# A change to a kernel

A Trainium2 kernel in raw Bass. Each change is traced through the code before it is run; then its result is given, and at the end why.

## The inputs

From the reference program:

~~~python
D_MODEL = 1024
BATCH = 1
SEQ = 256
DEPTH = 1
N_META = 16
BLOCK = 128
LEAD_PAD = BLOCK - N_META
SB_HEAD_DIM = 64
SB_WIDTH = D_MODEL // 2
SB_HEADS = SB_WIDTH // SB_HEAD_DIM
HG_HEAD_DIM = 128
HG_WIDTH = D_MODEL - SB_WIDTH
HG_HEADS = HG_WIDTH // HG_HEAD_DIM
MIX_WIDTH = SB_WIDTH + HG_WIDTH
IN_SPLITS = [SB_WIDTH, SB_WIDTH, SB_WIDTH, HG_WIDTH, HG_WIDTH, HG_WIDTH, HG_WIDTH]
IN_PROJ_WIDTH = sum(IN_SPLITS)
N_GROUPS = 4
EXPERTS_PER_GROUP = 8
N_EXPERTS = N_GROUPS * EXPERTS_PER_GROUP
TOP_K_IN_GROUP = 2
EXPERT_FF = D_MODEL // 2
MOE_BLOCK = 128
EPS = 1e-6
DEPTH_2 = 2
N_MEM = 256
HEAD_DIM = 64
MAIN_W = 3 * D_MODEL // 4
N_HEADS = MAIN_W // HEAD_DIM
MEM_HEADS = 4
MEM_W = D_MODEL - MAIN_W
MEM_HEAD_DIM = MEM_W // MEM_HEADS
MIX_W = MAIN_W + MEM_W
NSA_KV_HEADS = 1
NSA_KV_W = NSA_KV_HEADS * HEAD_DIM
CMP_LEN = 32
CMP_STRIDE = 16
CMP_HIDDEN = 4 * HEAD_DIM
SLC_BLOCK = 64
SLC_TOPK = 16
WINDOW = 512
NSA_Q_CHUNK = 64
FORCE_SCORE = 1.0e4
MOBA_BLOCK = 256
def setup_inputs(seed=0):
    out = dict(first_inputs(seed))
    for name, value in second_inputs(seed + 1).items():
        if name != "x":
            out[name + "_2"] = value
    return out
def setup_inputs(seed=0):
    import zlib
    import numpy as np
    out = dict(_drawn_inputs(seed))
    spreads = {}
    factors = {'hg_gain': 3.282,
     'g_ffn': 2.777,
     'b_router_group': 7.214,
     'b_router_expert': 6.059,
     'g_final': 2.701,
     'a_cmp_pe_k_2': 8.0,
     'a_cmp_w1_k_2': 3.085,
     'a_cmp_w2_k_2': 3.262,
     'a_cmp_pe_v_2': 6.098,
     'a_w_mem_kv_2': 2.828,
     'b_w_mem_kv_2': 2.88,
     'ffn_conv_b_2': 8.0}
    for name, (base, spread) in spreads.items():
        noise = np.random.default_rng([zlib.crc32(name.encode()), seed]).standard_normal(out[name].shape)
        drawn = base * np.exp(spread * noise) if base else spread * noise
        out[name] = jnp.asarray(drawn.astype(out[name].dtype))
    for name, factor in factors.items():
        out[name] = (out[name] * factor).astype(out[name].dtype)
    return out
~~~

## The kernel

This version passes the check below. Parts that the changes do not touch are left out, as marked.

~~~python
from contextlib import ExitStack
import concourse.bass as bass
import numpy as np
from concourse import mybir
F32 = mybir.dt.float32
BF16 = mybir.dt.bfloat16
U8 = mybir.dt.uint8
I32 = mybir.dt.int32
ALU = mybir.AluOpType
ACT = mybir.ActivationFunctionType
AX = mybir.AxisListType
P = 128
T = 256
TB = T // P
D = 1024
KT = D // P
META = 16
S1 = META + T
UNIT = 4096
RING = 6
HALF = 512
# ... lines 22 to 28 left out
MEM = 256
# ... lines 30 to 32 left out
N_CMP = (T - CMP_LEN) // CMP_STRIDE + 1
CMP_PAD = 16
BUCKETS, MAX_DIST = 32, 128
# ... lines 36 to 41 stand in the diff
DUO_UNITS = ("gate", "up", "gate", "up", "down", "down")
PASSES = T // SLOTS
ALPHA = 4.0 ** 0.25
# ... lines 45 to 49 left out
LOGITS = 6
# ... lines 51 to 57 left out
PACK_ROWS = 116
CONV_ROWS = 3 * FFT
LAYER_PACK = {"ln1_g": (CONV_ROWS, 8), "ln1_b": (CONV_ROWS + 8, 8), "ln2_g": (CONV_ROWS + 16, 8), "ln2_b": (CONV_ROWS + 24, 8)}
LAYER_ROWS = CONV_ROWS + 32
def bucket_table():
    def rows(dist):
        n = np.maximum(dist, 0)
        half = BUCKETS // 2
        nf = np.maximum(n, 1).astype(np.float32)
        large = half + (np.log(nf / half) / np.float32(np.log(MAX_DIST / half)) * (BUCKETS - half)).astype(np.int32)
        bucket = np.where(n < half, n, np.minimum(large, BUCKETS - 1))
        out = np.zeros((BUCKETS + 1, len(dist)), np.float32)
        out[bucket, np.arange(len(dist))] = dist >= 0
        out[BUCKETS] = dist < 0
        return out
    return np.concatenate([rows(T - 1 - np.arange(DIST_REV)), rows(np.arange(DIST_FWD) - FWD_ZERO)], 1)
def ring_units():
    order = [("w_in", c) for c in (4, 3, 0, 1, 2)] + [("scratch", 0), ("w_in", 5), ("w_in", 6), ("w_out", 0), ("w_out", 1)]
    first = {"moe": len(order)}
    order += [(f"{w}{u // 2 % 2 if u < 4 else u % 2}", e) for e in range(DUOS) for u, w in enumerate(DUO_UNITS) if e != 1 or u >= 2]
    first["second"] = len(order)
    order += [("mem", 0), ("mem_kv_a", 0), ("a_in", 0), ("a_in", 1), ("a_in", 2), ("cmp_k", 0)]
# ... lines 80 to 88 stand in the diff
    return order, first
class Jobs:
    def __init__(self, banks):
        self.jobs, self.at, self.banks = [], {}, banks
    def add(self, name, engine, n):
        self.at[name] = len(self.jobs)
        self.jobs += [engine] * n
    def add_part(self, name, i, engine):
        self.at[name, i] = len(self.jobs)
        self.jobs.append(engine)
    def number(self, name, i=0):
        return self.at[name, i] if (name, i) in self.at else self.at[name] + i
    def bank(self, name, i=0):
        return self.number(name, i) % self.banks
# ... lines 103 to 116 left out
def between(name, tb):
    return {("xTa", 1): [("mem_a", 1)], ("xTf0", 0): [("mem_b", 2)], ("xTf0", 1): [("mem_b", 3)]}.get((name, tb), [])
# ... lines 119 to 126 left out
    for what, i in first_block_order():
# ... lines 128 to 136 left out
        for what, part in beside(i):
            j.add_part(what, part, emptier(what, part))
    for what, part in last_rows():
        j.add_part(what, part, emptier(what, part))
    def add_normed(name):
        for tb in range(TB):
# ... lines 143 to 178 left out
    for layer in range(2):
# ... lines 180 to 188 left out
def build(nc, x, meta_tokens, lb_logits, g_mix, w_in, sb_gain, hg_gain, w_out, g_ffn, w_router_group,
# ... lines 190 to 194 left out
    units, first_unit = ring_units()
    jobs = plan_jobs()
    att = attention_units()
    with ExitStack() as ctx:
        def sb(name, shape, dt=F32):
            return ctx.enter_context(nc.sbuf_tensor(name, shape, dt))
        def sem(name):
            return ctx.enter_context(nc.semaphore(name))
        bank = [ctx.enter_context(nc.psum_tensor(f"bank{i}", [P, HALF], F32)) for i in range(8)]
        ring = sb("ring", [P, RING, UNIT])
        X = sb("X", [P, TB, D])
        R = sb("R", [P, TB, D])
        wide_rows = sb("wide_rows", [P, KT * S1 + 2 * D])
        XT = wide_rows[:, 0:KT * S1].rearrange("p (k t) -> p k t", t=S1)
        rowvec = wide_rows[:, KT * S1:].rearrange("p (a d) -> p a d", d=D)
        mem_kv = sb("mem_kv", [P, 4, 2, MEM])
# ... lines 211 to 213 left out
        zeros = sb("zeros", [P, HALF], BF16)
        level_mask = sb("level_mask", [P, 8, P], U8)
        level_maskf = sb("level_maskf", [P, P])
        cols = sb("cols", [P, PACK_ROWS + 2 * LAYER_ROWS])
# ... lines 218 to 226 left out
        def view(at, n, *dims):
            v = arena[:, at:at + n]
            if len(dims) == 2:
                return v.rearrange("p (a b) -> p a b", b=dims[1])
            if len(dims) == 3:
                return v.rearrange("p (a b c) -> p a b c", b=dims[1], c=dims[2])
            return v
        used = [0]
        def take(n, *dims):
            used[0] += n
            assert used[0] <= ARENA, used
            return view(used[0] - n, n, *dims)
# ... lines 239 to 279 left out
        dist_out = arena[0:HEADS, at_hgi + 1000:at_hgi + 1000 + DIST_REV + DIST_FWD]
        used[0] = 0
# ... lines 282 to 291 stand in the diff
        gact = [take(HALF) for _ in range(2)]
        hid = [take(HALF) for _ in range(2)]
        turned_sb = [take(HALF) for _ in range(2)]
# ... lines 295 to 298 left out
        used[0] = late
# ... lines 300 to 311 left out
        pc = view(at_k + 2 * T, 2 * HEADS * 32, 2, HEADS * 32)
        hidT = view(at_k + 2 * T + 768, 4 * 32, 4, 32)
        kz = view(at_k + 2 * T + 896, 2 * CMP_PAD, 2, CMP_PAD)
# ... lines 315 to 320 stand in the diff
        expanded = sem("expanded")
        spare_in = [sem(f"spare_in{i}") for i in range(2)]
        landed = [sem(f"landed{i}") for i in range(RING)]
# ... lines 324 to 347 left out
        moe = {k: sem(f"moe_{k}") for k in ("picks", "gathered", "taken", "gate_up", "silu", "hidden", "turned",
                                            "turned_copied", "down", "row", "extra_known", "gated", "combined")}
        ov = {k: sem(f"over_{k}") for k in ("picks", "loaded", "gathered", "taken", "up", "silu", "hidden", "turned",
                                            "turned_copied", "down", "row", "gated", "done")}
        ov_places, ov_saved, ov_back = sem("over_places"), sem("over_saved"), sem("over_back")
# ... lines 353 to 359 stand in the diff
        ln_done, normed = sem("ln_done"), sem("normed")
        mask_ready = sem("mask_ready")
        conv1 = {ph: sem(f"{ph}_conv1") for ph in ("ffn0", "ffn1")}
# ... lines 363 to 365 left out
        at_l, at_m, at_x, at_e, at_r, at_p, at_t, at_tc, at_o, at_oc = (
# ... lines 367 to 375 left out
        w_at = {}
# ... lines 377 to 382 left out
        def use_count(n):
            return sum(arrivals(m) for m in range(n % RING, n + 1, RING))
        emptied = {"A": emptied_a, "V": emptied_v}
        def to_fill(pe, name, i=0):
            n = jobs.number(name, i)
            if n >= jobs.banks:
                engine, count = jobs.emptied(n - jobs.banks)
                pe.wait_ge(emptied[engine], count)
            return bank[n % jobs.banks]
        def filled(engine, name, i=0):
# ... lines 393 to 395 left out
        def wait_emptied(engine, name, i=0):
            who, count = jobs.emptied(jobs.number(name, i))
            engine.wait_ge(emptied[who], count)
# ... lines 399 to 402 left out
        def chained(engine, semaphore):
            count = [0]
            def step(instruction):
                count[0] += 1
                instruction.then_inc(semaphore, 1)
                engine.wait_ge(semaphore, count[0])
            return step
        def width(u):
            _, kind, _, tb, _ = att[u]
# ... lines 412 to 422 left out
        def sm(at, n):
            return small[:, at:at + n]
        def quad_pick(tb, i):
# ... lines 426 to 431 stand in the diff
        def _(sp):
# ... lines 433 to 462 left out
            def wait_read(n):
                what, c = units[n]
                if what == "scratch":
                    sp.wait_ge(wT_used, 2 * SB_HEADS)
                elif (what, c) == ("mem", 0):
                    return
                elif (what, c) in last_job:
                    sp.wait_ge(job_done, jobs.number(*last_job[what, c]) + 1)
                elif what[:-1] in ("gate", "up"):
                    sp.wait_ge(moe["gate_up"], 2 * c + int(what[-1]) + 1)
                elif what[:-1] == "down":
                    sp.wait_ge(moe["down"], 2 * c + int(what[-1]) + 1)
# ... lines 475 to 481 stand in the diff
                    return
                if n >= RING:
                    wait_read(n - RING)
                if what == "mem":
                    sp.dma_start(mem_rows, mem_2[0].rearrange("(b p) d -> p b d", p=P)).then_inc(landed[n % RING], 16)
                    return
                if what[:-1] == "ffn_in":
                    w = ffn_w_in_2[int(what[-1])].rearrange("(k p) (h n) -> p k h n", p=P, h=2)
                    dst = ring[:, n % RING, :].rearrange("p (k h n) -> p k h n", h=2, n=256)
                    for h in range(2):
                        sp.dma_start(dst[:, :, h, :], w[:, :, h, c * 256:(c + 1) * 256]).then_inc(landed[n % RING], 16)
                    return
                elif what[:-1] == "ffn_out":
                    rows = slice(c * 4 * P, min((c + 1) * 4 * P, D_FF))
# ... lines 496 to 502 left out
                sp.dma_start(dst, src).then_inc(landed[n % RING], 16)
# ... lines 504 to 535 left out
            base = first_unit["moe"]
# ... lines 537 to 539 left out
            for u in range(2):
                for r in range(2):
                    _, src = expert_half(DUO_UNITS[u], 0, base, slice(2, 4))
# ... lines 543 to 579 left out
        def _(pe):
            def transposes(name, i, pairs):
                out_bank = to_fill(pe, name, i)
                for (rows, at, n), src in pairs:
                    last = pe.transpose(out_bank[0:rows, at:at + n], src, ident[0:n, 0:n])
                last.then_inc(job_done, 1)
            def product(dst, pairs):
                for k, (lhsT, rhs) in enumerate(pairs):
                    last = pe.matmul(dst, lhsT, rhs, start=k == 0, stop=k == len(pairs) - 1)
                return last
# ... lines 590 to 596 left out
            def normed_to_cols(name, ahead, rows=X, ready=normed, awake=(0, 0, 0), at=(5, 5, 5)):
                for tb in range(TB):
                    keep_awake(awake[tb], at[tb])
                    pe.wait_ge(ready, ahead + tb + 1)
                    for j in range(2):
                        transposes(*((name + "_last", 0) if (tb, j) == (1, 1) else (name, 2 * tb + j)), [((P, r * P, P), rows[:, tb, (4 * j + r) * P:(4 * j + r + 1) * P]) for r in range(4)])
                    for what, part in between(name, tb):
                        mem_product(what, part)
                keep_awake(awake[2], at[2])
                for j in range(3):
                    wait_emptied(pe, name, j)
                wait_emptied(pe, name + "_last")
# ... lines 609 to 639 left out
            def mem_product(name, part):
                if (name, part) == ("mem_a", 0):
                    wait_emptied(pe, "memT", 3)
                w = wait_weights(pe, ("mem_kv" + name[-2:], 0)).rearrange("p (k n) -> p k n", n=HALF)
                b = to_fill(pe, name, part)
                m = part % 2
                if part < 2:
                    pairs = [(w[:, k, m * P:(m + 1) * P], memT[:, k, :]) for k in range(KT)]
                else:
                    pairs = [(memT[:, k, m * P:(m + 1) * P], w[:, k, MEM:2 * MEM]) for k in range(KT)]
                product(b[:, 0:MEM], pairs).then_inc(job_done, 1)
# ... lines 651 to 834 left out
            def rows_from(name, keys, lhs):
                for tb in range(TB):
                    for n, key in enumerate(keys):
                        w = wait_weights(pe, key).rearrange("p (k n) -> p k n", n=HALF)
                        b = to_fill(pe, name, 2 * tb + n)
                        product(b[:, :], [(lhs[:, k, tb * P:(tb + 1) * P], w[:, k, :]) for k in range(KT)]).then_inc(job_done, 1)
# ... lines 841 to 845 left out
            product(b[:, 0:EXPERTS], [(tri[:, :], sel[0])])
            product(b[:, EXPERTS:2 * EXPERTS], [(everyone, sel[0]), (tri[:, :], sel[1])])
# ... lines 848 to 870 stand in the diff
                    dst = bank[2 + k // 4][:, (k % 4) * P:(k % 4 + 1) * P]
                    last = product(dst, [(R[:, tb, k * P:(k + 1) * P], quad_pick(tb, i)) for tb in range(TB)])
# ... lines 873 to 907 left out
            def weights_of(e, u):
                slot = ring[:, duo_at(e, u) % RING, :]
                return by_expert([slot[:, r * half_unit:(r + 1) * half_unit] for r in range(2)], u)
# ... lines 911 to 1118 left out
            def tiles(name, job, w_of_tiles):
# ... lines 1120 to 1146 left out
            for kv in range(2):
                b = to_fill(pe, "cmp_hT", kv)
                rows = slice(32 * kv, 32 * kv + N_CMP)
# ... lines 1150 to 1178 left out
            for name, i in (("cmp_l", 0), ("cmp_l", 1), ("a_qm", 0), ("mem_b", 1), ("cmp_pT", 0), ("cmp_pT", 1)):
                wait_emptied(pe, name, i)
# ... lines 1181 to 1220 stand in the diff
            for j in range(3):
                tiles("b_k", j, [kv_cols((2 * j + r) * P, P) for r in range(2)])
            for i, (tb, at, n) in enumerate([(tb, at, n) for at, n in ((768, 256), (1024, 512)) for tb in range(TB)]):
                b = to_fill(pe, "b_v", i)
                product(b[:, 0:n], [(XT[:, k, tb * P:(tb + 1) * P], kv_cols(at, n)(k)) for k in range(KT)]).then_inc(job_done, 1)
# ... lines 1226 to 1232 left out
                wait_emptied(pe, "b_q", j)
            wait_emptied(pe, "b_qm")
# ... lines 1235 to 1242 stand in the diff
            def empty(name, i, *moves):
                b = filled(act, name, i)
# ... lines 1245 to 1260 left out
            act.activation(junk, X[:, 0, :], ACT.Square, accum_out=sm(0, 1)).then_inc(sq_ready, 1)
            step(act.activation(view(at_lev + D, D)[0:META, :], meta, ACT.Square, accum_out=small[0:META, 2:3]))
            act.wait_ge(stat_ready, 1)
            act.activation(small[0:META, 5:6], small[0:META, 2:3], ACT.Sqrt, scale=1.0 / D, bias=small[0:META, 15:16]).then_inc(sq_ready, 1)
# ... lines 1265 to 1331 left out
            def columns(name, tb, j, scale_of):
                b = filled(act, name, j)
                for r in range(4):
                    k = 4 * j + r
                    last = act.activation(XT[:, k, tb * P:(tb + 1) * P], b[:, r * P:(r + 1) * P], ACT.Copy, scale=scale_of(k))
                last.then_inc(emptied_a, 1)
# ... lines 1338 to 1396 left out
            def turned(e):
                return act.activation(turned_sb[e % 2], bank[e % 2][:, :], ACT.Copy)
# ... lines 1399 to 1483 left out
            def attend(layer):
                mine = [u for u, key in enumerate(att) if key[0] == layer]
                def exps(u):
                    act.wait_ge(at_x, u + 1)
                    w = width(u)
                    for seg in range(2):
                        last = act.activation(logit[u % LOGITS][:, seg, 0:w], logit[u % LOGITS][:, seg, 0:w], ACT.Exp,
                                              bias=sm(540 + 8 * (u % LOGITS) + seg, 1), accum_out=sm(542 + 8 * (u % LOGITS) + seg, 1))
                    last.then_inc(at_e, 1)
                def trans(u):
# ... lines 1494 to 1497 left out
                    act.activation(pT[u % 2][:, 0:n], bank[4 + u % 2][:, 0:n], ACT.Copy).then_inc(at_tc, 1)
# ... lines 1499 to 1508 left out
            def ffn(layer):
# ... lines 1510 to 1533 stand in the diff
            norm_root(1)
            empty_ln("xTb", 0, 2)
# ... lines 1536 to 1548 left out
        def _(dve):
            step = chained(dve, dve_step)
            tt, ts, stt = dve.tensor_tensor, dve.tensor_scalar, dve.scalar_tensor_tensor
            def emptied_self():
                dve.wait_ge(emptied_v, emptied_self.count)
# ... lines 1554 to 1982 left out
            def attend(layer):
                mine = [u for u, key in enumerate(att) if key[0] == layer]
                def biased(u):
                    _, kind, pair, tb, h = att[u]
# ... lines 1987 to 1989 left out
                    done = halves_by(u)
# ... lines 1991 to 2006 left out
                def row_scale(u):
                    _, kind, pair, tb, h = att[u]
# ... lines 2009 to 2015 left out
                def outputs(u):
                    g, _ = group_of(u)
                    if groups[g][-1] != u:
                        return
                    _, kind, pair, _, _ = att[u]
                    dve.wait_ge(at_o, u + 1)
                    k = (PAIRS if kind == "mem" else 0) + pair
                    dve.tensor_copy(mixT[:, k, :], bank[6 + g % 2][:, 0:T]).then_inc(at_oc, 1)
                n = len(mine)
                for i in range(n + LOGITS + 1):
                    if i < n:
                        biased(mine[i])
                    if 1 <= i < n + 1:
# ... lines 2029 to 2035 stand in the diff
                    dve.wait_ge(sq_ready, 8 + 2 * k + tb)
                    step(dve.reciprocal(root(tb), root(tb)))
                    return ts(X[:, tb, :], X[:, tb, :], mean(tb), root(tb), ALU.subtract, ALU.mult)
                def gained(tb):
# ... lines 2040 to 2042 left out
                    tt(v, v, rowvec[:, 1, :], ALU.add).then_inc(ln_done, 1)
                for tb in range(TB):
# ... lines 2045 to 2050 left out
                    centred(tb).then_inc(normed, 1)
                    if turned is None:
                        dve.wait_ge(normed, 3 + 2 * k + tb)
# ... lines 2054 to 2059 stand in the diff
                at = PACK_ROWS + layer * LAYER_ROWS
                return name, (at + LAYER_PACK[f"ln{which}_g"][0], at + LAYER_PACK[f"ln{which}_b"][0])
            def add_row(name):
                def add(tb, n):
                    b = filled(dve, name, 2 * tb + n)
                    v = X[:, tb, n * HALF:(n + 1) * HALF]
                    count_emptied(stt(v, v, ALPHA, b[:, :], ALU.mult, ALU.add))
# ... lines 2067 to 2110 stand in the diff
        def _(pool):
            step = chained(pool, pool_chain)
# ... lines 2113 to 2117 left out
            pool.memset(zeros[:, :], 0.0).then_inc(zero_ready, 1)
# ... lines 2119 to 2122 left out
            pool.iota(iota_i[:, :], pattern=[[1, SLOTS]], base=0, channel_multiplier=0).then_inc(iota_done, 1)
# ... lines 2124 to 2151 left out
            def gated_norm(tb):
                pool.wait_ge(gated_rows, tb + 1)
                rows = R[:, tb, HALF:2 * HALF]
# ... lines 2155 to 2165 left out
            pool.wait_ge(job_done, jobs.number("mT1", 1) + 1)
# ... lines 2167 to 2171 left out
            def load_rowvec(*vectors):
                for i, v in enumerate(vectors):
                    src = bass.AP(tensor=v.tensor, offset=v.offset, ap=[[0, P], [1, D]])
                    pool.dma_start(rowvec[:, i, :], src).then_inc(rowvec_in, 16)
# ... lines 2176 to 2181 left out
            pool.wait_ge(ln_done, 1)
            load_rowvec(ln1_g_2[0], ln1_b_2[0])
            def attend(layer):
                for u in [u for u, key in enumerate(att) if key[0] == layer]:
                    pool.wait_ge(at_r, u + 1)
# ... lines 2187 to 2200 stand in the diff
        "g_final", "mem_2", "rel_bias_2", "a_w_in_2", "a_cmp_pe_k_2", "a_cmp_w1_k_2", "a_cmp_w2_k_2", "a_cmp_pe_v_2",
        "a_cmp_w1_v_2", "a_cmp_w2_v_2", "a_w_mem_kv_2", "a_w_out_2", "shared_w_kv_2", "b_w_in_2", "b_w_mem_kv_2",
# ... lines 2203 to 2219 left out
~~~

## The check

Each version is built for the chip and then run in the instruction-level simulator with its race detector on. The run must end, and the outputs must be finite and agree with the reference within bounds. A version can fail by a data race, a semaphore race, a deadlock, NaN or inf, wrong values, a read of memory that it has not written, or a refusal by the build. The simulator fills memory that was never written with NaN and refuses most reads of bytes that still belong to an earlier tile. The race detector takes semaphore waits and drains, with what follows from them, as order. Queue order serves between TensorE's matmuls and transposes, except in the row-tile case below; on another engine it does not order a compute instruction's write after an earlier compute instruction's read, whatever the distance. It also counts as data races, when nothing orders them, two engines on one PSUM bank and 32-partition quadrant, reads included; two matmuls from different row tiles of one tiling mode into one bank and quadrant; and two Pool instructions in which different Q7 cores both read or both write the same 16 partitions, the cores being counted from each operand's start partition. A wait on an engine's compute instruction covers its earlier compute instructions. Most reads of SBUF or PSUM bytes last written under another tensor's name are refused, padding included.

## Change 1, to the kernel above

~~~diff
--- before.py
+++ after.py
@@ -36,6 +36,8 @@
 D_FF = 2816
 FFT = D_FF // P
 STEPS_F = FFT // 2
+QUARTER = 4 * P
+LAST_PAIRS = (STEPS_F - 3, STEPS_F - 2, STEPS_F - 1)
 SLOTS = 32
 DUO = 2 * SLOTS
 DUOS = EXPERTS // 2
@@ -80,9 +82,7 @@
     order += [("mem", 1), ("a_out", 0), ("cmp_v", 0), ("mem_kv_b", 0), ("a_out", 1)]
     def ffn(layer):
         first[f"ffn{layer}"] = len(order)
-        for j in range(0, STEPS_F - 1, 2):
-            order.extend([(f"ffn_in{layer}", j), (f"ffn_in{layer}", j + 1), (f"ffn_out{layer}", j // 2)])
-        order.extend([(f"ffn_in{layer}", STEPS_F - 1), (f"ffn_out{layer}", STEPS_F // 2)])
+        order.extend([(f"ffn_in{layer}", j) for j in range(STEPS_F)] + [(f"ffn_out{layer}", j) for j in range((STEPS_F + 1) // 2)])
     ffn(0)
     order += [("kv", c) for c in range(3)] + [("b_in", c) for c in range(2)] + [("b_out", c) for c in range(2)]
     ffn(1)
@@ -282,10 +282,12 @@
         btab = take(HEADS * T, HEADS, T)
         cbias = take(2 * HEADS * CMP_PAD, 2, HEADS * CMP_PAD)
         at_hb = used[0]
-        hb = [take(2 * T, 2, T) for _ in range(2)]
-        work = [take(T) for _ in range(4)]
         ctmp = view(at_hb, 2 * T, 2, T)
-        late = used[0]
+        hidden_F = take(FFT * T, FFT, T)
+        at_sums = used[0]
+        w_sums = [take(4 * QUARTER, 4, QUARTER) for _ in range(2)] + [view(at_hb, 4 * QUARTER, 4, QUARTER)]
+        ab = [take(4 * P) for _ in range(3)]
+        late = at_hb + 2048
         used[0] = at_hb + 2 * T
         pick = take(TB * EXPERTS * SLOTS, TB, EXPERTS * SLOTS)
         xg = take(2 * KT * DUO, 2, KT * DUO)
@@ -315,6 +317,9 @@
         hrow = logit[0][:, 0, :]
         shift2 = view(at_pT, 2 * T, 2, T)
         mixT = XT[:, :, 0:T]
+        x_sums = R[:, :, :].rearrange("p a (b n) -> p (a b) n", n=QUARTER)
+        h_sums = [mem_kv[:, i].rearrange("p a b -> p (a b)").rearrange("p (s t) -> p s t", t=P) for i in (0, 2)] + [
+            ab[1].rearrange("p (s t) -> p s t", t=P)]
         by_dist = nc.dram_tensor("by_dist", [HEADS, DIST_REV + DIST_FWD], F32).ap()
         by_token = nc.dram_tensor("by_token", [HEADS, P, T], F32).ap()
         by_block = nc.dram_tensor("by_block", [HEADS, CMP_PAD, T], F32).ap()
@@ -353,7 +358,7 @@
         sums_ready = sem("sums_ready")
         phase_sems = {}
         for ph in ("ffn0", "ffn1"):
-            phase_sems[ph] = {k: sem(f"{ph}_{k}") for k in ("tile", "act", "hidden", "used", "first")}
+            phase_sems[ph] = {k: sem(f"{ph}_{k}") for k in ("tile", "w_sums", "x_sums", "h_sums", "kept", "summed", "act", "hidden", "used", "first")}
         act2 = {ph: sem(f"{ph}_gelu") for ph in ("ffn0", "ffn1")}
         mulp = {ph: sem(f"{ph}_mul") for ph in ("ffn0", "ffn1")}
         rowvec_in = sem("rowvec_in")
@@ -426,6 +431,24 @@
             return pick[:, tb, bass.ds(i * (2 * DUO), 2 * DUO)]
         def xg_tile(r, k):
             return xg[:, r, k * DUO:(k + 1) * DUO]
+        up_banks = [(bank[4], bank[5]), (bank[6], bank[7]), (bank[0], bank[1]), (bank[2], bank[3])]
+        down_banks = {1: bank[0], 2: bank[1], 3: bank[2], 6: bank[3], 5: bank[4], 7: bank[5], 4: bank[6]}
+        def ffn_at(layer, what, j):
+            return w_at[f"ffn_{what}{layer}", j]
+        def up_weights(layer, u):
+            w = ring[:, ffn_at(layer, "in", u // 2) % RING, :].rearrange("p (k h n) -> p k h n", h=2, n=256)
+            q = u % 2
+            return [[w[:, KT // 2 * j:KT // 2 * (j + 1), h, q * P:(q + 1) * P] for j in range(2)] for h in range(2)]
+        def down_weights(layer, p):
+            w = ring[:, ffn_at(layer, "out", p // 2) % RING, :].rearrange("p (k n) -> p k n", n=D)
+            return [[w[:, 2 * (p % 2) + j, n * HALF:(n + 1) * HALF] for n in range(2)] for j in range(2)]
+        def down_sums(p):
+            return w_sums[2 if p == STEPS_F - 1 else p % 2]
+        def hidden_sums(p):
+            return h_sums[2 if p == STEPS_F - 1 else p % 2]
+        def weights_landed(engine, layer, what, j):
+            n = ffn_at(layer, what, j)
+            engine.wait_ge(landed[n % RING], use_count(n))
         head_parts = ((SB_HEADS, SB_D, 30), (HG_HEADS, P, 38))
         block = ctx.enter_context(nc.Block())
         @block.sync
@@ -475,7 +498,11 @@
                 elif what[:-1] == "ffn_in":
                     sp.wait_ge(phase_sems["ffn" + what[-1]]["tile"], 2 * c + 2)
                 else:
-                    sp.wait_ge(phase_sems["ffn" + what[-1]]["used"], min(2 * c + 2, STEPS_F))
+                    ph = phase_sems["ffn" + what[-1]]
+                    if 2 * c + 1 < LAST_PAIRS[0]:
+                        sp.wait_ge(ph["used"], 2 * c + 2)
+                    else:
+                        sp.wait_ge(ph["first"], 7)
             def load(n):
                 what, c = units[n]
                 if arrivals(n) == 0:
@@ -848,23 +875,6 @@
             product(b[:, 2 * EXPERTS:3 * EXPERTS], [(everyone, sel[0]), (everyone, sel[1])]).then_inc(job_done, 1)
             wait_emptied(pe, "router", 1)
             wait_emptied(pe, "pos")
-            def clear_y():
-                for y in range(4):
-                    pe.matmul(bank[4 + y][:, :], zeros[:, 0:P], zeros[:, :], start=True, stop=False)
-            def down(hidden, w, first_block=None):
-                for tb in range(TB):
-                    for n in range(2):
-                        for q in range(2):
-                            last = pe.matmul(bank[4 + 2 * tb + n][:, :], hidden[:, q, tb * P:(tb + 1) * P],
-                                             w[:, q, n * HALF:(n + 1) * HALF], start=False, stop=first_block is not None and q == 1)
-                    if first_block is not None and tb == 0:
-                        last.then_inc(first_block, 1)
-                return last
-            def up(bank_at, tiles):
-                for ab, weights_of in enumerate(tiles):
-                    last = product(bank[bank_at][:, ab * T:(ab + 1) * T],
-                                   [(weights_of(k), XT[:, k, 0:T]) for k in range(KT)])
-                return last
             base = first_unit["moe"]
             def gather(i):
                 for k in range(KT):
@@ -1181,40 +1191,107 @@
             attend(0)
             pe.wait_ge(at_oc, 8)
             rows_from("a_out", [("a_out", 0), ("a_out", 1)], mixT)
-            def ffn(layer):
+            def ffn(layer, name, ahead):
                 ph = phase_sems[f"ffn{layer}"]
-                base = first_unit[f"ffn{layer}"]
-                def ffn_up(j, k):
-                    n = base + 3 * (j // 2) + j % 2
-                    pe.wait_ge(landed[n % RING], k * 32 + use_count(n))
-                    w = ring[:, n % RING, :].rearrange("p (k h n) -> p k h n", h=2, n=256)
-                    if j >= 1:
-                        pe.wait_ge(ph["hidden"], k * 8 + 2 * j - 1)
-                    for q in range(2):
-                        last = up(2 * (j % 2) + q, [lambda kk, h=h, q=q: w[:, kk, h, q * P:(q + 1) * P] for h in range(2)])
-                        last.then_inc(ph["tile"], 1)
-                def ffn_down(j, k, final=False):
-                    n = base + 3 * (j // 2) + (2 if j < STEPS_F - 1 else 1)
-                    if j % 2 == 0:
-                        pe.wait_ge(landed[n % RING], k * 16 + use_count(n))
-                    w = ring[:, n % RING, :].rearrange("p (k n) -> p k n", n=D)[:, 2 * (j % 2):2 * (j % 2) + 2, :]
-                    pe.wait_ge(ph["hidden"], k * 8 + (2 * j + 3))
-                    down(hb[j % 2], w, ph["first"] if final else None).then_inc(ph["used"], 1)
-                clear_y()
-                ffn_up(0, 0)
-                with pe.Fori(0, 2) as i:
-                    for u in range(4):
-                        ffn_up(u + 1, i)
-                        ffn_down(u, i)
-                for j in (8, 9):
-                    ffn_up(j + 1, 0)
-                    ffn_down(j, 0)
-                ffn_down(10, 0, final=True)
-            normed_to_cols("xTf0", 2, awake=(0, 0, 4))
-            wait_emptied(pe, "mem_b", 3)
-            ffn(0)
-            spare_bank = jobs.bank("xTb_last")
-            normed_to_cols("xTb", 4, awake=(4, 12, 6), at=(spare_bank, spare_bank, 4))
+                def up_sums(u, i, at, weights, columns):
+                    for k in range(KT // 2):
+                        last = pe.matmul(up_banks[u % 4][i][:, at * P:(at + 1) * P], weights(k), columns(k), start=k == 0, stop=k == KT // 2 - 1)
+                    return last
+                def turned(j, tb):
+                    return lambda k: XT[:, KT // 2 * j + k, tb * P:(tb + 1) * P]
+                def as_loaded(u, h, j):
+                    w = up_weights(layer, u)[h][j]
+                    return lambda k: w[:, k, :]
+                def summed(rows, i):
+                    return lambda k: rows[:, i, k * P:(k + 1) * P]
+                def first_columns(u, j):
+                    weights_landed(pe, layer, "in", u // 2)
+                    up_sums(u, j, 0, as_loaded(u, 0, j), turned(j, 0))
+                def up(u):
+                    s = w_sums[u % 2]
+                    if u >= 4:
+                        pe.wait_ge(ph["summed"], u - 3)
+                        first_columns(u, 0)
+                        first_columns(u, 1)
+                    pe.wait_ge(ph["w_sums"], 4 * u + 1)
+                    if u == 0:
+                        pe.wait_ge(ph["x_sums"], 1)
+                    up_sums(u, 0, 2, summed(s, 0), summed(x_sums, 0))
+                    pe.wait_ge(ph["w_sums"], 4 * u + 2)
+                    if u == 0:
+                        pe.wait_ge(ph["x_sums"], 2)
+                    up_sums(u, 0, 3, summed(s, 1), summed(x_sums, 1))
+                    pe.wait_ge(ph["w_sums"], 4 * u + 3)
+                    if u == 0:
+                        pe.wait_ge(ph["x_sums"], 3)
+                    up_sums(u, 0, 1, summed(s, 2), summed(x_sums, 2))
+                    if u == 0:
+                        pe.wait_ge(ph["x_sums"], 4)
+                    up_sums(u, 1, 2, as_loaded(u, 1, 1), summed(x_sums, 3))
+                    pe.wait_ge(ph["w_sums"], 4 * u + 4)
+                    up_sums(u, 1, 1, summed(s, 3), turned(1, 1)).then_inc(ph["tile"], 1)
+                def down(p, which):
+                    b, hs, ws = down_weights(layer, p), hidden_sums(p), down_sums(p)
+                    block = lambda j, tb: hidden_F[:, 2 * p + j, tb * P:(tb + 1) * P]
+                    left, right = {1: (block(0, 0), b[0][0]), 2: (block(1, 0), b[1][0]), 3: (hs[:, 3, :], b[1][1]),
+                                   4: (block(1, 1), ws[:, 3, :]), 5: (hs[:, 0, :], ws[:, 0, :]), 6: (hs[:, 2, :], ws[:, 2, :]),
+                                   7: (hs[:, 1, :], ws[:, 1, :])}[which]
+                    return pe.matmul(down_banks[which][:, :], left, right, start=p == 0, stop=p == STEPS_F - 1)
+                def sums_of(p, n):
+                    pe.wait_ge(ph["w_sums"], 4 * FFT + 4 * p + n)
+                pe.wait_ge(normed, ahead + 1)
+                for j in range(2):
+                    transposes(name, j, [((P, r * P, P), X[:, 0, (4 * j + r) * P:(4 * j + r + 1) * P]) for r in range(4)])
+                for what, part in between(name, 0):
+                    mem_product(what, part)
+                for j in range(2):
+                    wait_emptied(pe, name, j)
+                    for u in range(2):
+                        first_columns(u, j)
+                pe.wait_ge(normed, ahead + 2)
+                for j in range(2):
+                    transposes(*((name + "_last", 0) if j == 1 else (name, 2)), [((P, r * P, P), X[:, 1, (4 * j + r) * P:(4 * j + r + 1) * P]) for r in range(4)])
+                for what, part in between(name, 1):
+                    mem_product(what, part)
+                wait_emptied(pe, name, 2)
+                wait_emptied(pe, name + "_last")
+                for what, part in between(name, 1):
+                    wait_emptied(pe, what, part)
+                for u in range(2, 4):
+                    for j in range(2):
+                        first_columns(u, j)
+                for u in range(FFT):
+                    up(u)
+                pe.wait_ge(ph["summed"], FFT - 2)
+                for p in range(LAST_PAIRS[0]):
+                    if p % 2 == 0:
+                        weights_landed(pe, layer, "out", p // 2)
+                    pe.wait_ge(ph["hidden"], 2 * p + 2)
+                    down(p, 1)
+                    down(p, 2)
+                    pe.wait_ge(ph["h_sums"], p + 1)
+                    down(p, 3)
+                    if p == 0:
+                        pe.wait_ge(ph["summed"], FFT)
+                    for n, which in enumerate((5, 7, 6, 4)):
+                        sums_of(p, n + 1)
+                        last = down(p, which)
+                    last.then_inc(ph["used"], 1)
+                weights_landed(pe, layer, "out", LAST_PAIRS[0] // 2)
+                weights_landed(pe, layer, "out", LAST_PAIRS[-1] // 2)
+                pe.wait_ge(ph["hidden"], FFT)
+                pe.wait_ge(ph["h_sums"], STEPS_F)
+                pe.wait_ge(ph["x_sums"], 8)
+                for which in (1, 6, 5, 2, 3, 7, 4):
+                    for p in LAST_PAIRS:
+                        if which == 6 and p < STEPS_F - 1:
+                            sums_of(p, 3)
+                        elif which == 4 and p < STEPS_F - 1:
+                            sums_of(p, 4)
+                        last = down(p, which)
+                    last.then_inc(ph["first"], 1)
+            ffn(0, "xTf0", 2)
+            normed_to_cols("xTb", 4, awake=(4, 12, 6), at=(7, 7, 7))
             wk = [wait_weights(pe, ("kv", c)).rearrange("p (k n) -> p k n", n=HALF) for c in range(3)]
             def kv_cols(at, n):
                 return lambda k: wk[at // HALF][:, k, at % HALF:at % HALF + n]
@@ -1235,8 +1312,7 @@
             attend(1)
             pe.wait_ge(at_oc, 16)
             rows_from("b_out", [("b_out", 0), ("b_out", 1)], mixT)
-            normed_to_cols("xTf1", 6, awake=(0, 9, 6))
-            ffn(1)
+            ffn(1, "xTf1", 6)
         @block.scalar
         def _(act):
             step = chained(act, act_step)
@@ -1510,24 +1586,27 @@
                 ph = phase_sems[f"ffn{layer}"]
                 at_w = PACK_ROWS + layer * LAYER_ROWS
                 at_b = PACK["conv_b"][0] + layer * FFT
-                def gelu_step(j, k):
-                    for q in range(2):
-                        act.wait_ge(ph["tile"], k * 8 + (2 * j + q + 1))
-                        if j >= 1:
-                            act.wait_ge(ph["hidden"], k * 8 + 2 * j - 1 + q)
-                        act.activation(work[(2 * j + q) % 4], bank[2 * (j % 2) + q][:, 0:T], ACT.Identity,
-                                       scale=cols[:, bass.ds(k * 8 + (at_w + 2 * FFT + 2 * j + q), 1)],
-                                       bias=cols[:, bass.ds(k * 8 + (at_b + 2 * j + q), 1)]).then_inc(ph["act"], 1)
-                    for q in range(2):
-                        act.wait_ge(mulp[f"ffn{layer}"], k * 8 + (2 * j + q + 1))
-                        w = work[(2 * j + q) % 4]
-                        act.activation(w, w, ACT.Gelu_apprx_tanh).then_inc(act2[f"ffn{layer}"], 1)
-                gelu_step(0, 0)
-                with act.Fori(0, 2) as i:
-                    for u in range(4):
-                        gelu_step(u + 1, i)
-                for j in (9, 10):
-                    gelu_step(j, 0)
+                def keep_first(u):
+                    act.wait_ge(ph["tile"], u + 1)
+                    if u >= 3:
+                        act.wait_ge(ph["hidden"], u - 2)
+                    act.activation(ab[u % 3][:, 0:P], up_banks[u % 4][0][:, 0:P], ACT.Copy).then_inc(ph["kept"], 1)
+                def tap(u):
+                    act.wait_ge(ph["summed"], u + 1)
+                    act.activation(hidden_F[:, u, :], ab[u % 3][:, 0:T], ACT.Identity, scale=cols[:, at_w + 2 * FFT + u:at_w + 2 * FFT + u + 1],
+                                   bias=cols[:, at_b + u:at_b + u + 1]).then_inc(ph["act"], 1)
+                def gelu(u):
+                    act.wait_ge(mulp[f"ffn{layer}"], u + 1)
+                    act.activation(hidden_F[:, u, :], hidden_F[:, u, :], ACT.Gelu_apprx_tanh).then_inc(act2[f"ffn{layer}"], 1)
+                for u in range(FFT + 2):
+                    if u < FFT:
+                        keep_first(u)
+                    if 1 <= u < FFT + 1:
+                        tap(u - 1)
+                    if u >= 2:
+                        gelu(u - 2)
+                act.wait_ge(ph["first"], 1)
+                act.activation(ab[0], down_banks[1][:, :], ACT.Copy).then_inc(ph["kept"], 1)
             norm_root(0)
             empty_ln("xTf0", 0, 1)
             ffn(0)
@@ -2029,7 +2108,7 @@
                         row_scale(mine[i - 1])
                     if i >= LOGITS + 1:
                         outputs(mine[i - (LOGITS + 1)])
-            def layer_norm(k, add, turned=None):
+            def layer_norm(k, add, turned=None, turned_sums=None):
                 mean = lambda tb: sm(628 + 2 * tb, 1)
                 root = lambda tb: sm(600 + tb, 1)
                 def centred(tb):
@@ -2054,6 +2133,8 @@
                         gained(tb)
                 if turned is not None:
                     empty_last(*turned)
+                    if turned_sums is not None:
+                        turned_sums()
                     for tb in range(TB):
                         gained(tb)
             def ln_cols(name, layer, which):
@@ -2067,44 +2148,113 @@
                     emptied_self()
                 return add
             def add_y(name):
+                first = phase_sems[name]["first"]
+                rows = lambda tb, n: X[:, tb, n * HALF:(n + 1) * HALF]
+                both = X[:, 1, :].rearrange("p (n d) -> p n d", n=2)
+                product = lambda i: down_banks[i][:, :]
+                halves = lambda v: v.unsqueeze(1).broadcast_to([P, 2, HALF])
+                u2 = ab[0]
                 def add(tb, n):
-                    if tb == 0:
-                        dve.wait_ge(phase_sems[name]["first"], 1)
-                    else:
-                        dve.wait_ge(phase_sems[name]["used"], STEPS_F)
-                    v = X[:, tb, n * HALF:(n + 1) * HALF]
-                    step(stt(v, v, ALPHA, bank[4 + 2 * tb + n][:, :], ALU.mult, ALU.add))
+                    if (tb, n) == (0, 0):
+                        dve.wait_ge(first, 1)
+                        stt(rows(0, 0), rows(0, 0), ALPHA, product(1), ALU.mult, ALU.add)
+                        dve.wait_ge(first, 2)
+                        dve.wait_ge(phase_sems[name]["kept"], FFT + 1)
+                        step(tt(u2, u2, product(6), ALU.add))
+                        stt(rows(0, 1), rows(0, 1), ALPHA, u2, ALU.mult, ALU.add)
+                        step(stt(both, both, ALPHA, halves(u2), ALU.mult, ALU.add))
+                        dve.wait_ge(first, 3)
+                        tt(rows(0, 1), rows(0, 1), product(5), ALU.add)
+                        tt(rows(1, 1), rows(1, 1), product(5), ALU.add)
+                        dve.wait_ge(first, 4)
+                        step(tt(rows(0, 0), rows(0, 0), product(2), ALU.add))
+                    elif (tb, n) == (0, 1):
+                        dve.wait_ge(first, 5)
+                        step(tt(rows(0, 1), rows(0, 1), product(3), ALU.add))
+                    elif (tb, n) == (1, 0):
+                        dve.wait_ge(first, 6)
+                        step(tt(both, both, halves(product(7)), ALU.add))
+                        dve.wait_ge(first, 7)
+                        step(tt(rows(1, 0), rows(1, 0), product(4), ALU.add))
                 return add
+            def ffn_columns_summed(layer, name):
+                def sums():
+                    ph = phase_sems[f"ffn{layer}"]
+                    low = lambda tb: XT[:, 0:KT // 2, tb * P:(tb + 1) * P]
+                    high = lambda tb: XT[:, KT // 2:KT, tb * P:(tb + 1) * P]
+                    s = [x_sums[:, i, :].rearrange("p (k t) -> p k t", t=P) for i in range(4)]
+                    wait_emptied(dve, name, 2)
+                    emptied_self()
+                    tt(s[0], low(1), low(0), ALU.subtract).then_inc(ph["x_sums"], 1)
+                    tt(s[1], high(1), low(1), ALU.subtract).then_inc(ph["x_sums"], 1)
+                    dve.wait_ge(ph["x_sums"], 1)
+                    tt(s[2], high(1), s[0], ALU.subtract).then_inc(ph["x_sums"], 1)
+                    dve.wait_ge(ph["x_sums"], 3)
+                    tt(s[3], high(0), s[2], ALU.subtract).then_inc(ph["x_sums"], 1)
+                return sums
             def ffn(layer):
                 name = f"ffn{layer}"
                 ph = phase_sems[name]
                 at_w = PACK_ROWS + layer * LAYER_ROWS
-                def conv_step(j, k):
-                    tap = lambda t, q: cols[:, bass.ds(k * 8 + (at_w + t * FFT + 2 * j + q), 1)]
-                    for q in range(2):
-                        w, a = work[(2 * j + q) % 4], bank[2 * (j % 2) + q]
-                        dve.wait_ge(ph["act"], k * 8 + (2 * j + q + 1))
-                        stt(w[:, 1:T], a[:, 0:T - 1], tap(1, q), w[:, 1:T], ALU.mult, ALU.add).then_inc(conv1[name], 1)
-                        dve.wait_ge(conv1[name], k * 8 + (2 * j + q + 1))
-                        stt(w[:, 2:T], a[:, 0:T - 2], tap(0, q), w[:, 2:T], ALU.mult, ALU.add).then_inc(mulp[name], 1)
-                    for q in range(2):
-                        dve.wait_ge(act2[name], k * 8 + (2 * j + q + 1))
-                        if j >= 1:
-                            dve.wait_ge(ph["used"], k * 4 + max(j - 1, 1))
-                        tt(hb[j % 2][:, q, :], work[(2 * j + q) % 4], bank[2 * (j % 2) + q][:, T:2 * T], ALU.mult).then_inc(ph["hidden"], 1)
-                dve.memset(sm(862, 1), 0.0).then_inc(ph["hidden"], 1)
-                conv_step(0, 0)
-                with dve.Fori(0, 2) as i:
-                    for u in range(4):
-                        conv_step(u + 1, i)
-                for j in (9, 10):
-                    conv_step(j, 0)
+                def summed(u):
+                    (x, y), r = up_banks[u % 4], ab[u % 3]
+                    twos = lambda v: v.rearrange("p (a b) -> p a b", b=P)
+                    dve.wait_ge(ph["kept"], u + 1)
+                    step(tt(r[:, 3 * P:4 * P], r[:, 0:P], x[:, P:2 * P], ALU.add))
+                    step(tt(twos(r[:, P:3 * P]), twos(x[:, 2 * P:4 * P]), r[:, 3 * P:4 * P].unsqueeze(1).broadcast_to([P, 2, P]), ALU.add))
+                    tt(r[:, 3 * P:4 * P], r[:, 2 * P:3 * P], x[:, 2 * P:3 * P], ALU.add)
+                    step(tt(r[:, 0:P], r[:, 0:P], y[:, 0:P], ALU.add))
+                    tt(r[:, P:3 * P], r[:, P:3 * P], y[:, P:3 * P], ALU.add).then_inc(ph["summed"], 1)
+                def conv(u):
+                    tap = lambda t: cols[:, at_w + t * FFT + u:at_w + t * FFT + u + 1]
+                    w, a = hidden_F[:, u, :], ab[u % 3]
+                    dve.wait_ge(ph["act"], u + 1)
+                    stt(w[:, 1:T], a[:, 0:T - 1], tap(1), w[:, 1:T], ALU.mult, ALU.add).then_inc(conv1[name], 1)
+                    dve.wait_ge(conv1[name], u + 1)
+                    stt(w[:, 2:T], a[:, 0:T - 2], tap(0), w[:, 2:T], ALU.mult, ALU.add).then_inc(mulp[name], 1)
+                def gate(u):
+                    dve.wait_ge(act2[name], u + 1)
+                    tt(hidden_F[:, u, :], hidden_F[:, u, :], ab[u % 3][:, 2 * P:4 * P], ALU.mult).then_inc(ph["hidden"], 1)
+                def hidden_summed(p):
+                    s = hidden_sums(p)
+                    block = lambda j, tb: hidden_F[:, 2 * p + j, tb * P:(tb + 1) * P]
+                    dve.wait_ge(ph["hidden"], 2 * p + 2)
+                    if 2 <= p < STEPS_F - 1:
+                        dve.wait_ge(ph["used"], p - 1)
+                    step(tt(s[:, 0, :], block(0, 1), block(1, 1), ALU.add))
+                    tt(s[:, 1, :], block(0, 0), block(0, 1), ALU.subtract)
+                    step(tt(s[:, 2, :], s[:, 0, :], block(0, 0), ALU.subtract))
+                    tt(s[:, 3, :], block(1, 0), s[:, 2, :], ALU.subtract).then_inc(ph["h_sums"], 1)
+                def last_weights_summed():
+                    p = STEPS_F - 1
+                    w, s = down_weights(layer, p), down_sums(p)
+                    weights_landed(dve, layer, "out", p // 2)
+                    dve.wait_ge(ph["used"], 4)
+                    tt(s[:, 0, :], w[0][1], w[0][0], ALU.subtract).then_inc(ph["x_sums"], 1)
+                    tt(s[:, 1, :], w[1][1], w[0][1], ALU.subtract).then_inc(ph["x_sums"], 1)
+                    dve.wait_ge(ph["x_sums"], 5)
+                    tt(s[:, 2, :], w[1][1], s[:, 0, :], ALU.subtract).then_inc(ph["x_sums"], 1)
+                    dve.wait_ge(ph["x_sums"], 7)
+                    tt(s[:, 3, :], w[1][0], s[:, 2, :], ALU.subtract).then_inc(ph["x_sums"], 1)
+                for u in range(FFT + 2):
+                    if u < FFT:
+                        summed(u)
+                    if 1 <= u < FFT + 1:
+                        conv(u - 1)
+                    if u >= 2:
+                        gate(u - 2)
+                    if FFT - 4 <= u < FFT - 2:
+                        hidden_summed(u - (FFT - 4))
+                for p in range(2, STEPS_F):
+                    hidden_summed(p)
+                    if p == 5:
+                        last_weights_summed()
             attend(0)
-            layer_norm(0, add_row("a_out"), ln_cols("xTf0", 0, 1))
+            layer_norm(0, add_row("a_out"), ln_cols("xTf0", 0, 1), ffn_columns_summed(0, "xTf0"))
             ffn(0)
             layer_norm(1, add_y("ffn0"), ln_cols("xTb", 0, 2))
             attend(1)
-            layer_norm(2, add_row("b_out"), ln_cols("xTf1", 1, 1))
+            layer_norm(2, add_row("b_out"), ln_cols("xTf1", 1, 1), ffn_columns_summed(1, "xTf1"))
             ffn(1)
             layer_norm(3, add_y("ffn1"))
         @block.gpsimd
@@ -2187,14 +2337,49 @@
                     w = width(u)
                     v = logit[u % LOGITS][:, :, 0:w]
                     pool.tensor_tensor(v, v, sm(544 + 8 * (u % LOGITS), 2).unsqueeze(2).broadcast_to([P, 2, w]), ALU.mult).then_inc(at_p, 1)
+            def ffn(layer, normed_rows, *vectors):
+                ph = phase_sems[f"ffn{layer}"]
+                def up_summed(u):
+                    (a_low, a_high), (b_low, b_high) = up_weights(layer, u)
+                    s = [w_sums[u % 2][:, i, :].rearrange("p (k n) -> p k n", n=P) for i in range(4)]
+                    weights_landed(pool, layer, "in", u // 2)
+                    if u >= 2:
+                        pool.wait_ge(ph["tile"], u - 1)
+                    pool.tensor_tensor(s[0], b_low, b_high, ALU.add).then_inc(ph["w_sums"], 1)
+                    pool.tensor_tensor(s[1], a_low, b_low, ALU.subtract).then_inc(ph["w_sums"], 1)
+                    pool.wait_ge(ph["w_sums"], 4 * u + 1)
+                    pool.tensor_tensor(s[2], s[0], a_low, ALU.subtract).then_inc(ph["w_sums"], 1)
+                    pool.wait_ge(ph["w_sums"], 4 * u + 3)
+                    pool.tensor_tensor(s[3], a_high, s[2], ALU.subtract).then_inc(ph["w_sums"], 1)
+                def down_summed(p):
+                    w, s = down_weights(layer, p), down_sums(p)
+                    weights_landed(pool, layer, "out", p // 2)
+                    if p < 2:
+                        pool.wait_ge(ph["tile"], FFT - 1 + p)
+                    else:
+                        pool.wait_ge(ph["used"], p - 1)
+                    done = 4 * FFT + 4 * p
+                    pool.tensor_tensor(s[:, 0, :], w[0][1], w[0][0], ALU.subtract).then_inc(ph["w_sums"], 1)
+                    pool.tensor_tensor(s[:, 1, :], w[1][1], w[0][1], ALU.subtract).then_inc(ph["w_sums"], 1)
+                    pool.wait_ge(ph["w_sums"], done + 1)
+                    pool.tensor_tensor(s[:, 2, :], w[1][1], s[:, 0, :], ALU.subtract).then_inc(ph["w_sums"], 1)
+                    pool.wait_ge(ph["w_sums"], done + 3)
+                    pool.tensor_tensor(s[:, 3, :], w[1][0], s[:, 2, :], ALU.subtract).then_inc(ph["w_sums"], 1)
+                for u in range(FFT):
+                    up_summed(u)
+                    if u == 4:
+                        pool.wait_ge(ln_done, normed_rows)
+                        load_rowvec(*vectors)
+                for p in range(STEPS_F - 1):
+                    down_summed(p)
             attend(0)
-            pool.wait_ge(ln_done, 3)
-            load_rowvec(ln2_g_2[0], ln2_b_2[0])
+            pool.wait_ge(at_oc, 8)
+            ffn(0, 3, ln2_g_2[0], ln2_b_2[0])
             pool.wait_ge(ln_done, 5)
             load_rowvec(ln1_g_2[1], ln1_b_2[1])
             attend(1)
-            pool.wait_ge(ln_done, 7)
-            load_rowvec(ln2_g_2[1], ln2_b_2[1])
+            pool.wait_ge(at_oc, 16)
+            ffn(1, 7, ln2_g_2[1], ln2_b_2[1])
     return nc
 _INS = ("x", "meta_tokens", "lb_logits", "g_mix", "w_in", "sb_gain", "hg_gain", "w_out", "g_ffn", "w_router_group",
         "b_router_group", "w_router_expert", "b_router_expert", "w_expert_gate", "w_expert_up", "w_expert_down",
~~~

### Trace

1. Diff in order.
 - `QUARTER`, `LAST_PAIRS = (8, 9, 10)`: new constants.
 - `ring_units`: eleven `ffn_in`, then six `ffn_out`.
 - Arena: `hidden_F`, `w_sums`, `ab` replace `hb` and `work`; `x_sums` lies in `R`, `h_sums` in `mem_kv[:, 0]`, `mem_kv[:, 2]` and `ab[1]`.
 - Semaphores `w_sums`, `x_sums`, `h_sums`, `kept`, `summed` per phase.
 - Helpers: `up_banks`, `down_banks`, weight and sum views.
 - `wait_read`: new wait for `ffn_out`.
 - PE: seven products per 2x2 block in `up` and `down`.
 - ACT: `keep_first`, `tap`, `gelu`, and a last copy of `down_banks[1]`.
 - DVE: `add_y`, `ffn_columns_summed`, `summed`, `conv`, `gate`, `hidden_summed`, `last_weights_summed`.
 - Pool: weight sums, rowvec load moved inside.

2. Ring. Unit n waits for the reader of n-6. `ffn_in` c waits `tile >= 2c+2`. Tile 2c+2 follows PE's waits on all four `w_sums` of both tiles, so Pool's reads of that slot are also over. `ffn_out` c=0..3 waits `used` 2, 4, 6, 8; c=4 and 5 wait `first >= 7`. `ffn_out` 5 is index 16 and replaces index 10, released at tile 22. All six output units can be resident, and no cycle appears.

3. Is the up algebra right? Call the weights A11=a_low, A12=a_high, A21=b_low, A22=b_high. Pool makes S1=A21+A22, A11-A21, S2=S1-A11, A12-S2. DVE makes B12-B11, B22-B12, T2=B22-T1, B21-T2. In bank x, column blocks 0..3 hold P1, P6, P5, P7; bank y holds P2, P3, and P4 with its sign turned. `summed` makes r3=P1+P6, then r1=P5+r3, r2=P7+r3, r3=r2+P5, then adds y0 to r0 and y1, y2 to r1, r2. The result is C11, C12, C21, C22. The values are right.

4. Do several `start` groups in one bank clobber one another? Each group's four matmuls are issued in full before the next group in that bank starts. The Trainium skill's page on PSUM says that the first matmul clears bits, not data, so finished columns stay.

5. Up-bank reuse: `up(4)` waits `summed >= 1`, `up(21)` waits 18, which is tile 17 in the same pair. `summed(u)` waits `kept >= u+1`, so ACT's read of x precedes DVE's, and DVE's precedes PE's next write. Trip u=0: tile 1, kept 1, summed 1. Closed.

6. `ab` reuse and deadlock. `keep_first(3)` waits `hidden >= 1`, from `gate(0)` in DVE trip 2. That gate needs `gelu(0)` in ACT trip 2, which needs `conv(0)` from DVE trip 1, which needs `tap(0)` from ACT trip 1. Every arrow goes backward in trip number. At u=21, `hidden >= 19` is `gate(18)`, same `ab[0]`. No cycle.

7. Down banks. `summed >= 20` frees tiles up to 19, so banks 0..3 are free before products 1, 2, 3 (banks 0, 1, 2). Tiles 20 and 21 sit in banks 4/5 and 6/7; `summed >= 22` comes before banks 4, 5, 3, 6. The writes are ordered.

8. Down sums. Pool p=0 waits tile 21 and p=1 tile 22; p=9 waits `used >= 8`, which covers pair 7 in the same buffer. `h_sums` uses the same distance. p=10 uses `ab[1]`, last read by tile 19, with `hidden >= 22` waited. `w_sums[2]` covers hidden tiles 0..7, read by pairs 0..3, and DVE waits `used >= 4`. PE waits `x_sums >= 8` for its sums. The `w_sums` counts are 88+4p+n and reach 128. These match.

9. Down algebra: products 1..7 are P1..P7 with P4 negated by the last sum. `add_y` gives rows (0,0)=P1+P2, (0,1)=P1+P6+P5+P3, (1,0)=P1+P6+P7+P4', (1,1)=P1+P6+P5+P7. Right. Each VectorE instruction there has at most one PSUM tensor input.

10. Who touches bank 0 at the end of the phase? The PE's final list starts with `which` 1, and its last matmul brings `first` to 1. ACT then runs `act.wait_ge(ph["first"], 1)` and `act.activation(ab[0], down_banks[1][:, :], ACT.Copy).then_inc(ph["kept"], 1)`. `down_banks[1]` is `bank[0]`, all 128 partitions and 512 columns.

11. DVE in `add(0, 0)` runs `dve.wait_ge(first, 1)` and then `stt(rows(0, 0), rows(0, 0), ALPHA, product(1), ALU.mult, ALU.add)`. `product(1)` is `down_banks[1][:, :]`, again bank 0, all quadrants.
 Does anything order the two reads? The DVE wait `kept >= FFT + 1` = 23 stands after the `stt`, so it does not place ACT's copy before it. In the other direction, ACT's only wait before the copy is `first >= 1`, raised by PE; no DVE increment made after the `stt` is waited on by ACT there. ACT's earlier waits in this phase are on `tile`, `summed`, `mulp` and `hidden`, raised before `add_y`. Both readers are released by the same increment.

12. Could one be a harmless shared read? The check counts two engines on one bank and quadrant, reads included. The Trainium skill's PSUM page reports that ScalarE-read with VectorE-read on one bank and quadrant raises `PSUM_COLLISION`. Four quadrants are shared. The left-out lines of `layer_norm` before `add` likely do not supply the order from ACT's copy: `kept` is a name this diff adds and which they do not change to use.

13. Remaining places. The `late` region, `junk` and the job bank numbers lie in left-out lines; no fault is shown there. Pool tensors all start at partition 0, so cores keep to their own partitions. The rowvec load waits `ln_done` 3 or 7 after trip 4, and `gained` needs nothing from Pool's later sums.

14. Weighing: algebra, counts and ring order hold up. The unordered ACT and DVE reads of bank 0 occur in ffn0 already and depend on no schedule for being unordered. The forecast is a PSUM bank conflict reported by the race detector.

Verdict before the run: it fails with a data race (chance of passing: 6 in 100).

### Result

The version failed with a data race.

~~~text
PsumBankConflict: PSUM bank conflict (core 0): Activation READ(bank0) and the earlier DVE READ(bank0) both use PSUM bank 0, partitions 0-31, and nothing orders them: the earlier instruction is DVE instruction #748 and engine Activation is only synchronized with DVE instructions through #747.
Prior Instruction I-7638 : DVE TensorScalarPtr wait:S[ffn0_first]>=1 out=[dt.float32@X_set:[[2048, 128], [1, 512]]] in=[dt.float32@X_set:[[2048, 128], [1, 512]], 1.4142135623730951, dt.float32@bank0_set:[[512, 128], [1, 512]]] op0=AluOpType.mult reverse0=False op1=AluOpType.add reverse1=False apply_transpose=False is_tensor_scalar_addr=False is_scalar_tensor_tensor=True is_tensor_tensor_scan=False negate_second_output=False 
Current Instruction I-5801 : ACT Activation wait:S[ffn0_first]>=1 out=[dt.float32@arena_set+13184:[[15100, 128], [1, 512]]] in=[dt.float32@bank0_set:[[512, 128], [1, 512]], 0, 1, 0] func=ActivationFunctionType.Copy  update:S[ffn0_kept]++1
~~~

## Trying a fix

Step 11 found it: I-7638, DVE #748, is the `product(1)` `stt`; I-5801 is ACT's `ab[0]` copy. Both wait `ffn0_first` >= 1 on bank 0, while Activation knows DVE only through #747. The existing `kept` wait must precede that `stt`; `add_y` serves both layers.

~~~diff
--- before.py
+++ after.py
@@ -2158,7 +2158,7 @@
                     if (tb, n) == (0, 0):
                         dve.wait_ge(first, 1)
+                        dve.wait_ge(phase_sems[name]["kept"], FFT + 1)
                         stt(rows(0, 0), rows(0, 0), ALPHA, product(1), ALU.mult, ALU.add)
                         dve.wait_ge(first, 2)
-                        dve.wait_ge(phase_sems[name]["kept"], FFT + 1)
                         step(tt(u2, u2, product(6), ALU.add))
                         stt(rows(0, 1), rows(0, 1), ALPHA, u2, ALU.mult, ALU.add)
~~~

ACT raises `kept` to 23 on completing its bank 0 copy, so the DVE read now follows that read. ACT needs only `first` >= 1 and earlier gelu work, so the moved wait closes no cycle, and no count or space changes. The remaining risk is a second fault behind this one, likely in job banks, `mem_kv` or arena overlaps whose lines are left out. The printed bank orders and counts favour a pass. Chance of passing: 77 in 100.

The patched version passed the check.

The pass bears out the cause: with the wait for 23 ahead of the `stt`, nothing further was reported; the patched version was not run on a chip. It cures the fault in both layers, since the one `add_y` serves both. DVE's `stt` can no longer overlap ACT's copy, which is the overlap that bank 0 forbids. The remaining `first >= 1` wait is redundant but harmless, and the printed code shows no second place to mend.

## Why change 1 failed

The rule is in the stated check: two engines on one PSUM bank and quadrant, reads included, need an order. A shared producer's increment orders each reader after the write, but not the readers against each other. Before the change, ACT read no bank at this point: `add_y` took its sums from banks 4 to 7 with DVE alone.

The fault matters on a chip: the Trainium skill's PSUM page reports `PSUM_COLLISION` and mostly wrong data for overlapping ScalarE and VectorE reads. Whether these two overlap in time there is not run.

The trace in hindsight. The forecast before the run was right, and for the right cause. Steps 10 and 11 decided it, and step 12 tied them to the bank rule. Step 12 also argued about left-out lines of `layer_norm`, and the message confirms that nothing there orders the pair. Step 13 left `late`, `junk` and the job banks open on left-out lines; the patched version keeps them unchanged and passed, which settles them for the check, as it does the ring, the sums and the algebra of steps 2 to 9. One sentence of step 6 is false: not every arrow goes backward in trip number, since `gate(0)` needs `gelu(0)` of the same trip and `conv(0)` needs `tap(0)` of the same trip. DVE waits for ACT of the same trip, while ACT waits for DVE of an earlier trip only, so its conclusion that there is no cycle stands.

To carry over. When a change gives a second engine an access, reads included, to a PSUM bank and quadrant that another engine uses, check whether one producer increment releases both, and whether one of the two waits for the other's access before its own and not only before its use of the copied result.
